# A change to a kernel

A Trainium2 kernel in raw Bass. Each change is traced through the code before it is run; then its result is given, and at the end why.

## The inputs

From the reference program:

~~~python
D_MODEL = 1024
BATCH = 1
SEQ = 2048
DEPTH = 1
CHUNK = 64
N_MIXERS = 3
PLE_DIM = 256
D_FF = 4 * D_MODEL
NORM_EPS = 1e-6
SSM_GROUP = 16
SSM_GROUPS = D_MODEL // SSM_GROUP
SSM_STATE = 64
DT_MIN = 1e-3
DT_MAX = 1e-1
CONV_WIDTH = 3
FOX_HEAD_DIM = 64
FOX_HEADS = D_MODEL // FOX_HEAD_DIM
Q_BLOCK = 128
N_SSM_LAYERS = len(range(0, DEPTH, N_MIXERS))
N_CONV_LAYERS = len(range(1, DEPTH, N_MIXERS))
N_FOX_LAYERS = len(range(2, DEPTH, N_MIXERS))
D_MIX = D_MODEL
EPS = 1e-6
NEG = -1e30
ATT_HEAD_DIM = 64
D_ATT = D_MIX // 4
ATT_HEADS = D_ATT // ATT_HEAD_DIM
ATT_LEFT_CHUNKS = 8
ATT_BAND = (ATT_LEFT_CHUNKS + 1) * CHUNK
MAX_REL = 128
N_REL = 2 * MAX_REL + 1
D_ML = D_MIX // 2
ML_HEADS = 4
ML_HEAD_DIM = D_ML // ML_HEADS
ML_CONV = 4
D_CONV = D_MIX - D_ATT - D_ML
CONV_WIDTH_2 = 31
IN_SIZES = (D_ATT, D_ATT, D_ATT, D_ATT,
            D_ML, D_ML, D_ML, D_ML, D_ML,
            ML_HEADS, ML_HEADS,
            D_CONV, D_CONV, D_CONV)
def setup_inputs(seed=0):
    out = dict(first_inputs(seed))
    for name, value in second_inputs(seed + 1).items():
        if name != "x":
            out[name + "_2"] = value
    return out
def setup_inputs(seed=0):
    import zlib
    import numpy as np
    out = dict(_drawn_inputs(seed))
    spreads = {}
    factors = {'norm_ple': 2.747, 'ssm_lam_re': 8.0, 'ml_b_i_2': 5.173}
    for name, (base, spread) in spreads.items():
        noise = np.random.default_rng([zlib.crc32(name.encode()), seed]).standard_normal(out[name].shape)
        drawn = base * np.exp(spread * noise) if base else spread * noise
        out[name] = __import__('jax').numpy.asarray(drawn.astype(out[name].dtype))
    for name, factor in factors.items():
        out[name] = (out[name] * factor).astype(out[name].dtype)
    return out
~~~

## The kernel

This version passes the check below. Parts that the changes do not touch are left out, as marked.

~~~python
from contextlib import ExitStack
import concourse.bass as bass
from concourse import mybir
ALU = mybir.AluOpType
ACT = mybir.ActivationFunctionType
AX = mybir.AxisListType
F32 = mybir.dt.float32
F32R = mybir.dt.float32r
P = 128
SEQ = 2048
D = 1024
EPS = 1e-6
# ... lines 13 to 17 left out
def tools(nc, ctx):
# ... lines 19 to 23 left out
    def sb(name, shape, dt=F32):
        return ctx.enter_context(nc.sbuf_tensor(name, shape, dt))
    def ps(name, shape):
        return ctx.enter_context(nc.psum_tensor(name, shape, F32))
    def sem(name):
        held.append(nc.alloc_semaphore(name))
        return held[-1]
    return sb, ps, sem
T = 16
NCH = SEQ // T
NP = 32
# ... lines 35 to 40 left out
def s5_setup(nc, env, d, ctx):
    sb, ps, sem = tools(nc, ctx)
    U, Win, ident = env["U"], env["Win"], env["ident"]
    aT, eps = env["aT"], env["eps"]
    prm = sb("s5_prm", [P, 3, NP])
    bc = sb("s5_bc", [P, 4, NP, H])
    gain = sb("s5_gain", [P, NP, H])
# ... lines 48 to 73 left out
    act_prm, sq_done, rms_sqrt = sem("s5_act_prm"), sem("s5_sq_done"), sem("s5_rms_sqrt")
# ... lines 75 to 82 left out
    with nc.Block() as block:
# ... lines 84 to 249 left out
        def _(pool):
# ... lines 251 to 263 left out
            for q in range(NS):
# ... lines 265 to 277 left out
                pool.tensor_tensor(ab[:, 1], abt[:, 0], abt[:, 1], ALU.add).then_inc(ab_ready, 1)
# ... lines 279 to 304 left out
def s5_states(nc, env, d, ctx):
    sb, ps, sem = tools(nc, ctx)
    U, Win, aT, xs = env["U"], env["Win"], env["aT"], env["xs"]
# ... lines 308 to 315 left out
    with nc.Block() as block:
# ... lines 317 to 331 left out
        def _(act):
            for i in range(NP // 2):
                act.wait_ge(x_mm, i + 1)
                act.copy(xs[:, :, 2 * i:2 * i + 2, 1:NCH + 1], psx[i % 4][:]).then_inc(x_copied, 1)
        def scan(eng, chain, js):
# ... lines 337 to 363 left out
            for u in range(1, SU):
                o = [t1[:, r, js, 0:SC] for r in range(2)]
                times(o, [view[r][:, :, :, u - 1] for r in range(2)], ar, ai, [t2[:, r, js, 0:SC] for r in range(2)])
                eng.tensor_tensor(view[0][:, :, :, u], view[0][:, :, :, u], o[0], ALU.add).then_inc(chain, 1)
# ... lines 368 to 370 left out
            for c in range(1, SC):
# ... lines 372 to 374 left out
                eng.tensor_tensor(view[0][:, :, c], view[0][:, :, c], o[0], ALU.add).then_inc(chain, 1)
# ... lines 376 to 383 left out
def s5_outputs(nc, env, d, ctx):
    sb, ps, sem = tools(nc, ctx)
    U, xs, ident = env["U"], env["xs"], env["ident"]
# ... lines 387 to 483 left out
    sb, ps, sem = tools(nc, ctx)
    env["ident"] = ident = sb("ident", [P, P])
    env["eps"] = eps = sb("eps", [P, 1])
# ... lines 487 to 497 left out
def s5_stage(nc, env, d):
    with ExitStack() as stage:
        env["U"] = stage.enter_context(nc.sbuf_tensor("s5_U", [P, 2, 2 * NP, NCH], F32))
        env["aT"] = stage.enter_context(nc.sbuf_tensor("s5_aT", [P, 2, NP], F32))
        with ExitStack() as win:
            env["Win"] = win.enter_context(nc.sbuf_tensor("s5_Win", [P, NP, 2, 2, P], F32, side="right"))
            with ExitStack() as ctx:
                s5_setup(nc, env, d, ctx)
            env["xs"] = stage.enter_context(nc.sbuf_tensor("s5_xs", [P, 2, NP, NCH + 1], F32))
# ... lines 507 to 510 left out
NB = 2
TB = SEQ // NB
KD = D // P
F_GROUPS, F_TILES = 8, 4
N_GLU, N_MLP, N_PLE, N_FM, N_TM = 2 * KD, F_GROUPS * 2 * F_TILES, 2 * KD, 20, 14
# ... lines 516 to 519 left out
N_TILE = TILE_TM + N_TM
JOB_STAT1 = N_GLU
JOB_MLP = JOB_STAT1 + 1
JOB_STAT2 = JOB_MLP + F_GROUPS * (F_TILES + KD)
JOB_PLE = JOB_STAT2 + 1
JOB_STAT3 = JOB_PLE + N_PLE
# ... lines 526 to 530 left out
N_JOB = JOB_TM + sum(TM_JOBS)
# ... lines 532 to 537 left out
before = lambda j, by_act: sum(b == by_act for b in BY_ACT[:j])
# ... lines 539 to 546 left out
N_XADD = KD + KD * F_GROUPS + KD
assert N_TILE % 2 == 0 and N_JOB % 4 == 0
def dense(nc, env, d, ctx):
    sb, ps, sem = tools(nc, ctx)
    ident, eps = env["ident"], env["eps"]
    X = sb("X", [P, KD, TB])
    x_at = nc.sbuf_base - KD * TB * 4
    Tt = sb("Tt", [P, KD, TB])
    t_at = nc.sbuf_base - KD * TB * 4
    AH, AL = sb("AH", [P, KD, TB], F32R), sb("AL", [P, KD, TB], F32R)
    FH, FL = sb("FH", [P, F_TILES, TB], F32R), sb("FL", [P, F_TILES, TB], F32R)
    WR = [sb(f"WR{i}", [P, TB]) for i in range(2)]
    WH = [sb(f"WH{i}", [P, TB], F32R) for i in range(2)]
    WL = [sb(f"WL{i}", [P, TB], F32R) for i in range(2)]
    SG = [sb(f"SG{i}", [P, 2, TB // 2]) for i in range(2)]
    V = [sb(f"V{i}", [P, 2, TB // 2]) for i in range(2)]
    RB = sb("RB", [P, TB])
    ones = sb("ones_d", [P, P])
    cv_n, cu_n = 2 * TB * 4, -(-2 * (C_TAPS - 1 + TB) * 4 // 32) * 32
# ... lines 566 to 571 stand in the diff
    gains = sb("gains", [P, 4, KD])
    gwr = sb("gwr", [P, KD, 8])
    gwh, gwl = sb("gwh", [P, KD, 8], F32R), sb("gwl", [P, KD, 8], F32R)
    GH = [FH[:].rearrange("p a b -> p (a b)").rearrange("p (k n) -> p k n", k=KD), None]
    GL = [FL[:].rearrange("p a b -> p (a b)").rearrange("p (k n) -> p k n", k=KD), None]
    GH[1] = nc.alloc_sbuf_tensor_at("TH", [P, KD, 512], F32R, offset=t_at)[:]
    GL[1] = nc.alloc_sbuf_tensor_at("TL", [P, KD, 512], F32R, offset=t_at + KD * 512 * 4)[:]
    ps4 = [ps(f"ps_job{i}", [P, 2, TB // 2]) for i in range(4)]
    raw_loaded = [sem("raw_loaded0"), sem("raw_loaded1")]
    hi_done, raw_free = sem("w_hi_done"), sem("w_raw_free")
    job_done, sg_done, mix_done, xadd = sem("job_done"), sem("sg_done"), sem("mix_done"), sem("x_added")
    sq_done, acc_done, ln_done, r_done = sem("sq_done"), sem("acc_done"), sem("ln_done"), sem("r_done")
    t_done, ah_done, al_done, xfin = sem("t_done"), sem("ah_done"), sem("al_done"), sem("x_final")
# ... lines 585 to 590 stand in the diff
    halves = lambda v: v.rearrange("p (a b) -> p a b", a=2)
    with nc.Block() as block:
        @block.sync
        def _(sp):
            sp.dma_start(gains[:], d["gains"]).then_inc(ld_g, 16)
            sp.dma_start(gwr[:], d["w_gi"]).then_inc(ld_g, 16)
# ... lines 597 to 605 left out
            with sp.Fori(0, NB) as tb:
                tok = sp.snap(tb * TB, min_val=0, max_val=SEQ - TB)
                for n in range(2):
                    for a, name in ((AH, "y_hi"), (AL, "y_lo")):
                        src = d[name][:, :, bass.ds(sp.snap(tok + n * (TB // 2), min_val=0, max_val=SEQ - TB // 2), TB // 2)]
                        sp.dma_start(a[:, :, n * (TB // 2):(n + 1) * (TB // 2)].bitcast(F32),
                                     src.rearrange("k p n -> p k n")).then_inc(ld_y[n], 16)
                sp.dma_start(X[:], d["x_feat"][:, :, bass.ds(tok, TB)].rearrange("k p n -> p k n")).then_inc(ld_x, 16)
# ... lines 614 to 616 left out
                sp.wait_ge(al_done, 24 * tb + 16)
                sp.dma_start(Tt[:, 0:2], d["p_feat"][:, :, bass.ds(tok, TB)].rearrange("k p n -> p k n")).then_inc(ld_p, 16)
# ... lines 619 to 624 left out
                sp.sem_inc(x_stored, 1)
                sp.wait_ge(st_c, 16 * tb + 16)
                sp.sem_inc(x_stored, 1)
                sp.wait_ge(cu_free, tb + 1)
                sp.sem_inc(x_stored, 1)
                sp.wait_ge(t_done, 24 * tb + 24)
                sp.sem_inc(x_stored, 1)
                sp.wait_ge(job_done, N_JOB * tb + N_JOB)
                sp.sem_inc(x_stored, 1)
        @block.scalar
# ... lines 635 to 640 stand in the diff
                act.wait_ge(raw_loaded[s], 16 * w2 + 16)
                act.copy(dst, WR[s][:]).then_inc(hi_done, 1)
            def whi(w2, s):
                hi(w2, s, WH[s][:])
            act.wait_ge(ld_g, 32)
            act.copy(gwh[:], gwr[:]).then_inc(gh_done, 1)
            for s in range(2):
                whi(0, s)
            with act.Fori(0, NB) as tb:
                job0, w0 = tb * N_JOB, tb * (N_TILE // 2)
# ... lines 651 to 702 stand in the diff
                def ghi(i):
                    g = 0 if i < 2 else (i + 2) // 4
                    c = (i if i < 2 else (i - 2) % 4) * P
                    hi(w0 + (TILE_TM + i) // 2, i % 2, GH[g % 2][:, :, c:c + P])
                def take(j):
                    src, fn = ps4[(JOB_FM + j) % 4][:], ACT.Sigmoid if KINDS[j] in ("c_b", "tm_sigmoid") else ACT.Silu
# ... lines 709 to 714 stand in the diff
                            act.wait_ge(st_out[j % 2], 16 * N_STORE * tb + 16 * ((j - FIRST_V) // 2 + 1))
                            act.activation(V[j % 2][:], src, fn).then_inc(gated, 1)
                def store(j):
                    v = V[j % 2]
                    if BY_ACT[j]:
                        act.wait_ge(gated, N_BY_ACT * tb + (before(j, True) + 2))
                    elif KINDS[j] == "conv":
# ... lines 722 to 729 left out
                    elif KINDS[j] == "gi":
                        n = j - GI_AT
                        dst, src = d["gi"][:, bass.ds(tb * TB + n * (TB // 2), TB // 2)], v[0:8, 0]
                    else:
                        g = [i for i in range(4) if TM_AT + sum(TM_JOBS[:i]) <= j][-1]
                        n = j - TM_AT - sum(TM_JOBS[:g])
                        per = TB // TM_JOBS[g]
                        dst = d["tm"][bass.ds(tb * TB + n * per, per), sum(TM_COLS[:g]):sum(TM_COLS[:g + 1])]
# ... lines 738 to 740 left out
                for j in range(N_COPY):
                    if j < N_FM:
                        act.wait_ge(job_done, job0 + (JOB_FM + j + 1))
# ... lines 744 to 747 left out
                    for g in range(3):
                        if j == TM_AT + sum(TM_JOBS[:g]):
                            act.wait_ge(job_done, job0 + (JOB_FM + j))
# ... lines 751 to 765 left out
        def _(pool):
            pool.memset(ones[:], 1.0 / D).then_inc(ones_set, 1)
            pool.sem_inc(raw_free, 2)
            pool.sem_inc(fl_done, 2)
# ... lines 770 to 778 left out
            with pool.Fori(0, NB) as tb:
                w0 = tb * N_TILE
                def split(i):
                    for k in range(KD):
                        pool.wait_ge(ah_done, 24 * tb + (8 * i + k + 1))
                        pool.tensor_tensor(AL[:, k], Tt[:, k], AH[:, k].bitcast(F32), ALU.subtract).then_inc(al_done, 1)
# ... lines 785 to 787 left out
                split(0)
                with pool.Fori(0, F_GROUPS) as fg:
                    w1 = w0 + fg * (2 * F_TILES) + TILE_MLP
                    for f in range(F_TILES):
                        wlo(w1 + (f + 2), f % 2)
                        pool.wait_ge(fh_done, 32 * tb + 4 * fg + (f + 1))
                        pool.tensor_tensor(halves(FL[:, f]), V[f % 2][:], halves(FH[:, f]).bitcast(F32), ALU.subtract).then_inc(fl_done, 1)
                    for m2 in range(F_TILES):
                        wlo(w1 + (F_TILES + m2 + 2), m2 % 2)
                split(1)
                for k in range(2):
                    pool.wait_ge(ph_done, 2 * tb + k + 1)
                    pool.tensor_tensor(FL[:, k], Tt[:, k], FH[:, k].bitcast(F32), ALU.subtract).then_inc(pl_done, 1)
# ... lines 801 to 803 left out
                split(2)
# ... lines 805 to 810 left out
                    lo(w0 + (TILE_TM + i), i % 2, GL[g % 2][:, :, c:c + P], GH[g % 2][:, :, c:c + P],
                       WR[i % 2][:].rearrange("p (k n) -> p k n", k=KD))
                for s in range(2):
                    wlo(w0 + (N_TILE + s), s)
        @block.vector
# ... lines 816 to 822 stand in the diff
            dve.memset(mx_tail[:], 0.0).then_inc(mc, 1)
            dve.sem_inc(conv_out, 1)
# ... lines 825 to 835 stand in the diff
                        if base == 0:
                            dve.wait_ge(st_out[jj], 16 * N_STORE * tb + 16)
                        dve.tensor_tensor(V[jj][:], ps4[(job + 2 * jj + 1) % 4][:], SG[jj][:], ALU.mult).then_inc(mix_done, 1)
# ... lines 839 to 876 stand in the diff
                    x, out, m0 = MX[:, i % 2], V[j % 2], MC_INC * 8 * tb + MC_INC * i + 1
                    tail = slice(TB, TB + M_TAPS - 1)
                    dve.wait_ge(mc, m0)
                    dve.wait_ge(conv_out, 8 * tb + (i + 1))
                    dve.tensor_copy(halves(x[:, M_TAPS - 1:]), ps4[(JOB_FM + j) % 4][:]).then_inc(copied, 1)
# ... lines 882 to 884 left out
                    for k in range(M_TAPS):
                        xk = halves(x[:, k:k + TB])
                        dve.wait_ge(mc, m0 + (k + 1))
                        if k == 0:
                            step = dve.tensor_scalar(out[:], xk, m_w[:, i, 0:1], m_b[:, i:i + 1], ALU.mult, ALU.add)
                        else:
                            step = dve.scalar_tensor_tensor(out[:], xk, m_w[:, i, k:k + 1], out[:], ALU.mult, ALU.add)
                        step.then_inc(conv_out if k == M_TAPS - 1 else mc, 1)
                    dve.tensor_copy(mx_tail[:, i], x[:, tail]).then_inc(mc, 1)
                def add_tap(n):
                    k, t = n // 2, n % 2
                    xk = CU[:, t, k:k + TB]
                    if k == 0:
                        dve.wait_ge(cu_done, 4 * tb + (3 + t))
                        step = dve.tensor_scalar(CV[:, t], xk, c_w[:, t, 0:1], c_b[:, t:t + 1], ALU.mult, ALU.add)
                    else:
                        dve.wait_ge(tap, N_TAP * tb + (n - 1))
                        step = dve.scalar_tensor_tensor(CV[:, t], xk, c_w[:, t, k:k + 1], CV[:, t], ALU.mult, ALU.add)
# ... lines 903 to 905 left out
                dve.wait_ge(t_done, 24 * tb + 24)
                for t in range(2):
                    dve.tensor_copy(CU[:, t, 0:C_TAPS - 1], cu_tail[:, t]).then_inc(cu_done, 1)
                for j in range(N_COPY):
                    if not BY_ACT[j]:
                        dve.wait_ge(job_done, job0 + (JOB_FM + j + 1))
                    src = ps4[(JOB_FM + j) % 4]
                    if KINDS[j] == "c_a":
                        t = j - C_A.start
                        dve.wait_ge(gated, N_BY_ACT * tb + (t + 2))
                        dve.tensor_tensor(halves(CU[:, t, C_TAPS - 1:]), src[:], SG[t][:], ALU.mult).then_inc(copied, 1)
                        dve.wait_ge(copied, N_BY_DVE * tb + (before(j, False) + 1 + 4))
                        dve.sem_inc(cu_done, 1)
                    elif KINDS[j] == "conv":
                        convolve(j, j - M_QK.start)
                    elif KINDS[j] == "gi":
                        slot_free(j)
                        dve.tensor_copy(V[j % 2][0:8, 0], src[0:8, 0]).then_inc(copied, 1)
                    elif not BY_ACT[j]:
                        slot_free(j)
                        dve.tensor_copy(V[j % 2][:], src[:]).then_inc(copied, 1)
# ... lines 927 to 930 left out
                dve.tensor_copy(cu_tail[:], CU[:, :, TB:]).then_inc(cu_free, 1)
        @block.tensor
        def _(pe):
# ... lines 934 to 940 left out
            def job(slot, k_tiles, wh, wl, ah, al, wait=None, wait_half=None):
                for n in range(2):
                    if wait_half:
                        wait_half(n)
                    t = slice(n * (TB // 2), (n + 1) * (TB // 2))
                    last = product(ps4[slot][:, n], k_tiles,
                                   lambda k: ((wh(k), ah[:, k, t]), (wh(k), al[:, k, t]), (wl(k), ah[:, k, t])),
                                   wait if n == 0 else None)
# ... lines 949 to 958 stand in the diff
                w0 = tb * N_TILE
                with pe.Fori(0, N_GLU // 4) as b:
                    pe.wait_ge(copied, N_BY_DVE * tb + 4)
                    pe.wait_ge(gated, N_BY_ACT * tb + 1)
                    for j in range(4):
                        pe.wait_ge(raw_free, w0 + 4 * b + (j + 3))
                        pe.wait_ge(mix_done if j % 2 else sg_done, 16 * tb + 2 * b + (j // 2 + 1))
                        job(j, KD, *tile(j % 2), AH, AL,
                            wait_half=(lambda n: pe.wait_ge(ld_y[n], 32 * tb + 32)) if j == 0 else None)
                stat(JOB_STAT1 % 4, 32 * tb + 8)
                with pe.Fori(0, F_GROUPS) as fg:
                    w1 = w0 + fg * (2 * F_TILES) + TILE_MLP
                    x1 = N_XADD * tb + KD * fg
# ... lines 972 to 977 stand in the diff
                        if m % 2 == 0:
                            pe.wait_ge(raw_free, w1 + (F_TILES + m // 2 + 3))
                        if m < 4:
                            pe.wait_ge(relu_done, 32 * tb + 4 * fg + (m + 1))
                        else:
                            pe.wait_ge(xadd, x1 + (KD + m - 3 + 2))
                        job((JOB_MLP + F_TILES + m) % 4, F_TILES, *tile(m // 2 % 2, m % 2 * F_TILES), FH, FL,
                            (lambda k: pe.wait_ge(fl_done, 32 * tb + 4 * fg + (k + 1 + 2))) if m == 0 else None)
                stat(JOB_STAT2 % 4, 32 * tb + 16)
# ... lines 987 to 1001 stand in the diff
                        done = before(j - 4, by_act) + 1
                        if by_act:
                            pe.wait_ge(gated, N_BY_ACT * tb + (done + 1))
                        else:
                            pe.wait_ge(copied, N_BY_DVE * tb + (done + 4))
                for j in range(N_FM):
                    pe.wait_ge(raw_free, w0 + (TILE_FM + j + 3))
                    slot_read(j)
                    job((JOB_FM + j) % 4, KD, *tile(j % 2), AH, AL,
                        (lambda k: pe.wait_ge(al_done, 24 * tb + (16 + k + 1))) if j == 0 else None)
                pe.wait_ge(gl_done, 1)
                for n in range(2):
                    t = slice(n * (TB // 2), (n + 1) * (TB // 2))
                    slot_read(GI_AT + n)
                    product(ps4[(JOB_GI + n) % 4][0:8, 0], KD,
                            lambda k: ((gwh[:, k], AH[:, k, t]), (gwh[:, k], AL[:, k, t]), (gwl[:, k], AH[:, k, t]))
                            ).then_inc(job_done, 1)
                c, tiles = TM_AT, 0
                for g in range(4):
# ... lines 1021 to 1023 left out
                    per = TB // P // TM_JOBS[g]
                    for j in range(TM_JOBS[g]):
                        slot_read(c)
                        out = ps4[(JOB_FM + c) % 4][:].rearrange("p a b -> p (a b)")
                        for i in range(per):
                            t = slice((j * per + i) * P, (j * per + i + 1) * P)
                            last = product(out[:, i * n:(i + 1) * n], KD,
                                           lambda k: ((AH[:, k, t], GH[g % 2][:, k, 0:n]), (AL[:, k, t], GH[g % 2][:, k, 0:n]),
                                                      (AH[:, k, t], GL[g % 2][:, k, 0:n])))
                        last.then_inc(job_done, 1)
                        c += 1
A_HEADS, A_DIM = 4, 64
# ... lines 1036 to 1038 left out
WIN = 512 + QB
# ... lines 1040 to 1043 left out
def attention(nc, env, d, ctx):
    sb, ps, sem = tools(nc, ctx)
    ident, eps = env["ident"], env["eps"]
# ... lines 1047 to 1049 left out
    bias = sb("at_bias", [P, A_HEADS, WIN])
    gain = sb("at_gain", [P, 2])
# ... lines 1052 to 1068 left out
    sq_done, ms_done, ln_done, r_done, qk_done = (sem(f"at_{n}_done") for n in ("sq", "ms", "ln", "r", "qk"))
    qs_done, s_done, b_done, n_done, e_done, t_done, p_done, pv_done, rc_done, o_done, x_done, m_done = (
# ... lines 1071 to 1093 left out
    with nc.Block() as block:
        @block.sync
        def _(sp):
            sp.dma_start(qk[:], d["fm"][A_QK].rearrange("k p n -> p k n")).then_inc(ld_qk, 16)
            sp.dma_start(gain[:], d["att_gain"]).then_inc(ld_g, 16)
            sp.dma_start(z[:], d["fm"][A_Z].rearrange("k p n -> p k n")).then_inc(ld_z, 16)
            sp.dma_start(v[:], d["tm"][:, 0:A_HEADS * A_DIM].rearrange("(t p) n -> p t n", p=P)).then_inc(ld_v, 16)
            sp.dma_start(bias[:], d["att_bias"]).then_inc(ld_b, 16)
# ... lines 1102 to 1111 left out
        def _(pool):
            pool.wait_ge(ld_g, 16)
            pool.tensor_scalar(gain[:, 0:1], gain[:, 0:1], A_DIM ** -0.5, None, ALU.mult).then_inc(g_done, 1)
            pool.sem_inc(qs_done, 2)
# ... lines 1116 to 1129 left out
        def _(act):
            act.preload_act_table_set("natural_log_exp_and_others")
            act.wait_ge(ld_qk, 16)
            for i in range(N_NORM):
                t, c = i // NQ4, slice(i % NQ4 * QC, (i % NQ4 + 1) * QC)
                if i >= 2:
                    act.wait_ge(ms_done, i - 1)
                act.activation(sq[:, i % 2], qk[:, t, c], ACT.Square).then_inc(sq_done, 1)
                act.wait_ge(ms_done, i + 1)
                act.activation(lnv[:, i % 2], s_ps[i % 2][:, 0], ACT.Ln, bias=eps[:]).then_inc(ln_done, 1)
                act.wait_ge(ln_done, i + 1)
                if i >= 2:
                    act.wait_ge(qk_done, i - 1)
                act.activation(rr[:, i % 2], lnv[:, i % 2], ACT.Exp, scale=-0.5).then_inc(r_done, 1)
            def weigh(b, s, h, nb):
# ... lines 1145 to 1149 left out
                act.activation(e[:, i, w], sbv[:, i, w], ACT.Exp, bias=ng[:, i:i + 1], accum_out=sm[:, i:i + 1]).then_inc(e_done, 1)
            def copy(b, s, h, nb):
                u = A_HEADS * b + h
                act.wait_ge(t_done, u + 1)
                need(act, pv_done, u - 1)
                act.copy(pT[:, h % 2, 0:nb], t_ps[:, 0:nb * QB].rearrange("p (t n) -> p t n", n=QB)).then_inc(p_done, 1)
            schedule(act, [(1, weigh), (0, copy)])
        @block.vector
        def _(dve):
# ... lines 1159 to 1166 left out
            dve.memset(bias[0:64, :, WIN - 64:WIN], NEG).then_inc(bias_set, 1)
            dve.memset(bias[64:P, :, 0:64], NEG).then_inc(bias_set, 1)
            dve.wait_ge(m_done, 2)
            dve.wait_ge(g_done, 1)
            for i in range(N_NORM):
                t, c = i // NQ4, slice(i % NQ4 * QC, (i % NQ4 + 1) * QC)
                dve.wait_ge(r_done, i + 1)
# ... lines 1174 to 1177 left out
            def scores(b, s, h, nb):
# ... lines 1179 to 1184 left out
                dve.sem_inc(may_add, 1)
                dve.tensor_tensor_reduce(two(sbv[:, i, w]), s_ps[i][:, :, 0:hw], two(bias[:, h, w]), 1.0, -3e38,
                                         ALU.add, ALU.max, accum_out=mx[:, i:i + 1]).then_inc(b_done, 1)
# ... lines 1188 to 1208 left out
        def _(pe):
            pe.wait_ge(blk_set, 8)
            for i in range(N_NORM):
                pe.wait_ge(sq_done, i + 1)
                if i >= 2:
                    pe.wait_ge(ln_done, i - 1)
                pe.matmul(s_ps[i % 2][:, 0], blk[:], sq[:, i % 2], start=True, stop=True).then_inc(ms_done, 1)
# ... lines 1216 to 1225 left out
            def turn(b, s, h, nb):
# ... lines 1227 to 1231 left out
                last.then_inc(t_done, 1)
# ... lines 1233 to 1257 left out
    sb, ps, sem = tools(nc, ctx)
# ... lines 1259 to 1266 left out
def mlstm_prepare(nc, env, d, ctx):
    sb, ps, sem = tools(nc, ctx)
    ident, eps, qk, oz, tok, dec = (env[n] for n in ("ident", "eps", "m_qk", "m_oz", "m_tok", "m_dec"))
# ... lines 1270 to 1276 left out
    ld_g, ld_oz, ld_qk, a_done, v_done = sem("m_ld_g"), sem("m_ld_oz"), sem("m_ld_qk"), sem("m_a_done"), sem("m_v_done")
# ... lines 1278 to 1280 left out
    last = lambda v: by_chunk(v)[:, :, MC - 1]
    with nc.Block() as block:
        @block.sync
        def _(sp):
# ... lines 1285 to 1288 left out
            sp.wait_ge(v_done, 8)
# ... lines 1290 to 1296 left out
        def _(act):
# ... lines 1298 to 1300 left out
            act.activation(rT[:], rB[:], ACT.Abs, bias=bif[:, 1:2]).then_inc(a_done, 1)
            act.wait_ge(a_done, 1)
            act.activation(rT[:], rT[:], ACT.Exp, scale=-1.0).then_inc(a_done, 1)
            act.wait_ge(a_done, 2)
            act.activation(rT[:], rT[:], ACT.Ln, bias=1.0).then_inc(a_done, 1)
            act.wait_ge(v_done, 8)
            act.activation(rB[:], rB[:], ACT.Exp).then_inc(a_done, 1)
            act.activation(rC[:], rC[:], ACT.Exp, scale=-1.0).then_inc(a_done, 1)
            act.wait_ge(v_done, 9)
            act.activation(mp[:], dt[:], ACT.Exp).then_inc(a_done, 1)
            act.wait_ge(v_done, 10)
            act.activation(rE[:], rE[:], ACT.Exp).then_inc(a_done, 1)
# ... lines 1313 to 1319 left out
        def _(dve):
            dve.wait_ge(ld_g, 48)
            dve.tensor_scalar(rA[:], rA[:], bif[:, 0:1], None, ALU.add).then_inc(v_done, 1)
            dve.tensor_scalar(rE[:], rB[:], bif[:, 1:2], 0.0, ALU.add, ALU.min).then_inc(v_done, 1)
            dve.wait_ge(a_done, 3)
            dve.wait_ge(v_done, 2)
            dve.tensor_tensor(rB[:], rE[:], rT[:], ALU.subtract).then_inc(v_done, 1)
            dve.wait_ge(v_done, 3)
            dve.wait_ge(rst_set, 3)
            dve.tensor_tensor_scan(rC[:], rB[:], rA[:], 0.0, ALU.add, ALU.max).then_inc(v_done, 1)
            dve.tensor_tensor_scan(rE[:], rst[:], rB[:], 0.0, ALU.mult, ALU.add).then_inc(v_done, 1)
            dve.memset(mp[:, 0:1], 0.0)
            dve.wait_ge(v_done, 5)
            dve.tensor_copy(mp[:, 1:], by_chunk(rC[:])[:, 0:N_MC - 1, MC - 1]).then_inc(v_done, 1)
            dve.tensor_tensor(rT[:], rE[:], rC[:], ALU.subtract).then_inc(v_done, 1)
# ... lines 1335 to 1361 left out
def mlstm_chunks(nc, env, d, ctx):
    sb, ps, sem = tools(nc, ctx)
    ident, eps, qk, oz, tok, dec = (env[n] for n in ("ident", "eps", "m_qk", "m_oz", "m_tok", "m_dec"))
# ... lines 1365 to 1381 left out
    gain = sb("m_gain", [P, H])
# ... lines 1383 to 1391 left out
    S = {n: sem(f"m_{n}_done") for n in names}
    (ks_done, qp_done, sc_done, am_done, dm_done, s_done, kt_done, sd_done, kw_done, num_done, upd_done, c_done,
     ad_done, den_done, rec_done, h_done, hm_done, sq_done, rn_done, r_done, h2_done, h3_done, x_done, om_done) = S.values()
# ... lines 1395 to 1581 left out
C_TILES = 2
CN = 512
def conv_mixer(nc, env, d, ctx):
    sb, ps, sem = tools(nc, ctx)
    eps = env["eps"]
    z = sb("cv_z", [P, C_TILES, SEQ])
    acc = sb("cv_acc", [P, C_TILES, SEQ])
    par = sb("cv_par", [P, 2, C_TILES])
    ones = sb("cv_ones", [P, P])
# ... lines 1591 to 1594 left out
    mean, xc_done, sq_done, var, ln_done, r_done, y_done, s_done, out_done, st = (
# ... lines 1596 to 1658 left out
def final(nc, env, d, ctx):
    sb, ps, sem = tools(nc, ctx)
# ... lines 1661 to 1673 left out
    with nc.Block() as block:
# ... lines 1675 to 1708 left out
        def _(act):
            def split(c, s):
                act.wait_ge(ld_m[s], 8 * c + (16 - 8 * s))
                act.wait_ge(y_done, c + 1)
                act.copy(mh[:, s], m[:, s]).then_inc(mh_done, 1)
# ... lines 1714 to 1722 left out
        def _(pool):
            pool.sem_inc(ml_done, 2)
            def split(c, s):
                pool.wait_ge(mh_done, c + 1)
                pool.tensor_tensor(ml[:, s], m[:, s], mh[:, s].bitcast(F32), ALU.subtract).then_inc(ml_done, 1)
# ... lines 1728 to 1736 left out
        def _(dve):
            dve.memset(y[:, 0, 0:1], 0.0).then_inc(add_done, 2)
            dve.wait_ge(add_done, 2)
            def add(c, s):
# ... lines 1741 to 1813 left out
    for fg in range(F_GROUPS):
# ... lines 1815 to 1873 left out
~~~

## The check

Each version is built for the chip and then run in the instruction-level simulator with its race detector on. The run must end, and the outputs must be finite and agree with the reference within bounds. A version can fail by a data race, a semaphore race, a deadlock, NaN or inf, wrong values, a read of memory that it has not written, or a refusal by the build. The simulator fills memory that was never written with NaN and refuses most reads of bytes that still belong to an earlier tile.

## Change 1, to the kernel above

~~~diff
--- before.py
+++ after.py
@@ -566,6 +566,7 @@
     CV = nc.alloc_sbuf_tensor_at("CV", [P, 2, TB], F32, offset=x_at)
     CU = nc.alloc_sbuf_tensor_at("CU", [P, 2, C_TAPS - 1 + TB], F32, offset=x_at + cv_n)
     MX = nc.alloc_sbuf_tensor_at("MX", [P, 2, M_TAPS - 1 + TB], F32, offset=x_at + cv_n + cu_n)
+    RB2 = Tt[:, KD - 1]
     cu_tail, mx_tail = sb("cu_tail", [P, 2, C_TAPS - 1]), sb("mx_tail", [P, 8, M_TAPS - 1])
     m_w, m_b = sb("d_mw", [P, 8, M_TAPS]), sb("d_mb", [P, 8])
     c_w, c_b = sb("d_cw", [P, 2, C_TAPS]), sb("d_cb", [P, 2])
@@ -585,6 +586,7 @@
     relu_done, v_done, fh_done, fl_done = sem("relu_done"), sem("v_done"), sem("fh_done"), sem("fl_done")
     ld_x, ld_y, ld_p, ld_g = sem("ld_x"), [sem("ld_y0"), sem("ld_y1")], sem("ld_p"), sem("ld_gains")
     ph_done, pl_done, gh_done, gl_done, ones_set = sem("ph_done"), sem("pl_done"), sem("gh_done"), sem("gl_done"), sem("ones_set")
+    gsc_done, rr_done, ms_done = sem("gsc_done"), sem("rr_done"), sem("ms_done")
     x_stored, gated, conv_out, silu_out = sem("x_stored"), sem("gated"), sem("conv_out"), sem("silu_out")
     mc, tap, cu_done, cu_free, ld_c, st_c, tails_set = (sem(n) for n in ("mc", "tap", "cu_done", "cu_free", "ld_c", "st_c", "tails_set"))
     copied, st_out, st_x = sem("copied"), [sem("st_out0"), sem("st_out1")], sem("st_x")
@@ -635,6 +637,7 @@
         def _(act):
             act.sem_inc(sg_done, 2)
             act.sem_inc(gated, 1)
+            act.sem_inc(v_done, 2)
             for s in range(2):
                 act.sem_inc(st_out[s], 16)
             def hi(w2, s, dst):
@@ -651,52 +654,77 @@
                 def gates(job, tile2, count, b):
                     for j in range(4):
                         act.wait_ge(job_done, job0 + (job + 1 + j) + 4 * b)
-                        if j % 2 == 0:
-                            act.wait_ge(mix_done, 16 * tb + 2 * b + (j // 2 + 1 + (0 if job == 0 else KD)))
+                        if j % 2 == 0 and job:
+                            act.wait_ge(gsc_done, 8 * tb + 2 * b + (j // 2 + 3))
+                            act.activation(SG[j // 2][:], SG[j // 2][:], ACT.Sigmoid).then_inc(sg_done, 1)
+                        elif j % 2 == 0:
+                            act.wait_ge(mix_done, 16 * tb + 2 * b + (j // 2 + 1))
                             act.activation(SG[j // 2][:], ps4[(job + j) % 4][:], ACT.Sigmoid).then_inc(sg_done, 1)
                         whi(w0 + 2 * b + (tile2 + j // 2 + 1), j % 2)
-                def norm(i, job, xs):
+                def squares(n, k, count, gain=None):
+                    act.wait_ge(xadd, N_XADD * tb + (2 + count))
+                    if n % 8 >= 2 or n > 17:
+                        act.wait_ge(acc_done, 32 * tb + (n - 1))
+                    scale = {} if gain is None else {"scale": gain}
+                    act.activation(V[n % 2][:], halves(X[:, k]), ACT.Square, **scale).then_inc(sq_done, 1)
+                def inverse_rms(job, n, out):
+                    act.wait_ge(job_done, job0 + (job + 1))
+                    act.activation(SG[0][:], ps4[job % 4][:], ACT.Ln, bias=eps[:]).then_inc(ln_done, 1)
+                    act.wait_ge(ln_done, 4 * tb + n)
+                    act.activation(out, SG[0][:], ACT.Exp, scale=-0.5).then_inc(r_done, 1)
+                def norm(i, job, count, used):
                     act.preload_act_table_set("natural_log_exp_and_others")
                     for k in range(KD):
-                        xs(k)
-                        if k >= 2:
-                            act.wait_ge(acc_done, 32 * tb + (8 * i + k - 1))
-                        act.activation(V[k % 2][:], halves(X[:, k]), ACT.Square).then_inc(sq_done, 1)
-                    act.wait_ge(job_done, job0 + (job + 1))
-                    act.activation(SG[0][:], ps4[job % 4][:], ACT.Ln, bias=eps[:]).then_inc(ln_done, 1)
-                    act.wait_ge(ln_done, 4 * tb + (i + 1))
-                    act.activation(SG[1][:], SG[0][:], ACT.Exp, scale=-0.5).then_inc(r_done, 1)
+                        if i == 1 and k == 0:
+                            act.wait_ge(fl_done, 32 * tb + (4 * F_GROUPS + 2))
+                        squares(8 * i + k, k, count + (k + 1 if i else max(k + 1, KD - 1 + k % 2)))
+                        if k == 0:
+                            act.wait_ge(job_done, job0 + used)
+                        hi_part(i, k)
+                    inverse_rms(job, i + 1, halves(RB[:]))
+                def hi_part(i, k):
+                    act.wait_ge(t_done, 24 * tb + (8 * i + k + 1))
+                    act.copy(AH[:, k], Tt[:, k]).then_inc(ah_done, 1)
+                def last_norms():
+                    act.preload_act_table_set("natural_log_exp_and_others")
+                    for k in range(KD):
+                        count = KD * F_GROUPS + KD
+                        squares(16 + 2 * k, k, count + max(k + 1, KD - 1))
+                        squares(17 + 2 * k, k, count + KD, gains[:, 2, k:k + 1])
+                    inverse_rms(JOB_STAT3, 3, SG[1][:])
+                    act.wait_ge(ms_done, tb + 1)
+                    act.activation(V[1][:], V[0][:], ACT.Ln, bias=eps[:]).then_inc(ln_done, 1)
+                    act.wait_ge(ln_done, 4 * tb + 4)
+                    act.activation(V[1][:], V[1][:], ACT.Exp, scale=-0.5).then_inc(r_done, 1)
                 def split(i):
                     for k in range(KD):
-                        act.wait_ge(t_done, 24 * tb + (8 * i + k + 1))
-                        act.copy(AH[:, k], Tt[:, k]).then_inc(ah_done, 1)
+                        hi_part(i, k)
                 with act.Fori(0, N_GLU // 4) as b:
                     gates(0, 0, N_GLU, b)
-                norm(0, JOB_STAT1, lambda k: act.wait_ge(xadd, N_XADD * tb + (2 + KD)))
-                split(0)
+                norm(0, JOB_STAT1, 0, N_GLU)
                 with act.Fori(0, F_GROUPS) as fg:
                     w1 = w0 + fg * F_TILES + TILE_MLP // 2
                     for f in range(F_TILES):
                         n = 32 * tb + 4 * fg + f
                         act.wait_ge(job_done, job0 + fg * (F_TILES + KD) + (JOB_MLP + f + 1))
-                        act.wait_ge(v_done, n + 1)
-                        act.activation(SG[f % 2][:], ps4[(JOB_MLP + f) % 4][:], ACT.Relu).then_inc(relu_done, 1)
                         whi(w1 + (f // 2 + 1), f % 2)
+                        act.wait_ge(relu_done, n + 1)
+                        act.wait_ge(fl_done, n + 1)
+                        act.activation(V[f % 2][:], SG[f % 2][:], ACT.Square).then_inc(v_done, 1)
                         act.wait_ge(v_done, n + 3)
                         act.copy(halves(FH[:, f]), V[f % 2][:]).then_inc(fh_done, 1)
                     for m2 in range(F_TILES):
                         act.wait_ge(job_done, job0 + fg * (F_TILES + KD) + (JOB_MLP + F_TILES + 2 * m2 + 2))
                         whi(w1 + (F_TILES + m2) // 2 + 1, m2 % 2)
-                norm(1, JOB_STAT2, lambda k: act.wait_ge(xadd, N_XADD * tb + (2 + KD * F_GROUPS + k + 1)))
-                split(1)
+                norm(1, JOB_STAT2, KD * F_GROUPS, JOB_MLP + (F_GROUPS - 1) * (F_TILES + KD) + F_TILES)
                 act.wait_ge(ld_p, 16 * tb + 16)
                 for k in range(2):
                     act.copy(FH[:, k], Tt[:, k]).then_inc(ph_done, 1)
                 with act.Fori(0, N_PLE // 4) as b:
                     gates(JOB_PLE, TILE_PLE // 2, N_PLE, b)
-                norm(2, JOB_STAT3, lambda k: act.wait_ge(xadd, N_XADD * tb + (2 + N_XADD)))
-                norm(3, JOB_STAT3 + 1, lambda k: act.wait_ge(xfin, 8 * tb + (k + 1)))
+                last_norms()
                 split(2)
+                act.wait_ge(xfin, 8 * tb + 8)
                 act.dma_start(d["x2"][:, :, bass.ds(tb * TB, TB)].rearrange("k p n -> p k n"), X[:]).then_inc(st_x, 16)
                 tok = bass.ds(tb * TB, TB)
                 flat = lambda v: v.rearrange("p a b -> p (a b)")
@@ -709,6 +737,7 @@
                     if BY_ACT[j]:
                         act.wait_ge(job_done, job0 + (JOB_FM + j + 1))
                         if KINDS[j] == "c_b":
+                            act.wait_ge(xfin, 8 * tb + 8)
                             act.wait_ge(t_done, 24 * tb + 24)
                             act.activation(SG[j][:], src, fn).then_inc(gated, 1)
                         else:
@@ -816,7 +845,7 @@
         def _(dve):
             dve.memset(V[0][:, 0, 0:1], 0.0).then_inc(mix_done, 2)
             dve.memset(V[0][:, 0, 1:2], 0.0).then_inc(xadd, 2)
-            dve.memset(V[0][:, 0, 2:3], 0.0).then_inc(v_done, 2)
+            dve.sem_inc(gsc_done, 2)
             dve.memset(V[0][:, 0, 3:4], 0.0).then_inc(copied, 4)
             dve.wait_ge(copied, 4)
             dve.memset(cu_tail[:], 0.0).then_inc(tails_set, 1)
@@ -825,11 +854,18 @@
             dve.wait_ge(tails_set, 1)
             dve.wait_ge(ld_c, 64)
             dve.wait_ge(ld_g, 32)
+            dve.tensor_tensor(gains[:, 3], gains[:, 2], gains[:, 3], ALU.mult).then_inc(tails_set, 1)
+            dve.wait_ge(tails_set, 2)
             with dve.Fori(0, NB) as tb:
                 job0 = tb * N_JOB
                 def mix(job, base, b):
                     for jj in range(2):
                         m = 2 * b + jj
+                        if base:
+                            dve.wait_ge(r_done, 4 * tb + 2)
+                            dve.wait_ge(job_done, job0 + 4 * b + (job + 2 * jj + 1))
+                            dve.wait_ge(mix_done, 16 * tb + 2 * b + (KD + jj + 1))
+                            dve.tensor_tensor(SG[jj][:], ps4[(job + 2 * jj) % 4][:], halves(RB[:]), ALU.mult).then_inc(gsc_done, 1)
                         dve.wait_ge(sg_done, 16 * tb + (base % 16) + m + 3)
                         dve.wait_ge(job_done, job0 + 4 * b + (job + 2 * jj + 2))
                         dve.wait_ge(xadd, N_XADD * tb + m + (1 + (KD * F_GROUPS + KD if base else 0)))
@@ -839,38 +875,63 @@
                         dve.wait_ge(mix_done, 16 * tb + (base % 16) + m + 3)
                         xm = X[:, bass.ds(m, 1), :].rearrange("p o (a n) -> p (o a) n", a=2)
                         dve.tensor_tensor(xm, xm, V[jj][:], ALU.add).then_inc(xadd, 1)
-                def norm(i, out, done, count):
-                    a0 = 32 * tb + 8 * i
+                def add_up(n, acc):
+                    dve.wait_ge(sq_done, 32 * tb + (n + 1))
+                    first = n % 8 == 0 if n < 16 else n < 18
+                    if first:
+                        dve.tensor_copy(acc, V[n % 2][:]).then_inc(acc_done, 1)
+                    else:
+                        dve.wait_ge(acc_done, 32 * tb + n)
+                        dve.tensor_tensor(acc, acc, V[n % 2][:], ALU.add).then_inc(acc_done, 1)
+                def norm(i, count):
                     for k in range(KD):
-                        dve.wait_ge(sq_done, a0 + (k + 1))
-                        if k:
-                            dve.wait_ge(acc_done, a0 + k)
-                            dve.tensor_tensor(halves(RB[:]), halves(RB[:]), V[k % 2][:], ALU.add).then_inc(acc_done, 1)
-                        else:
-                            dve.tensor_copy(halves(RB[:]), V[0][:]).then_inc(acc_done, 1)
-                    dve.wait_ge(r_done, 4 * tb + (i + 1))
+                        dve.wait_ge(xadd, N_XADD * tb + (2 + count + k + 1))
+                        dve.tensor_scalar(Tt[:, k], X[:, k], gains[:, i, k:k + 1], None, ALU.mult).then_inc(t_done, 1)
+                        add_up(8 * i + k, halves(RB[:]))
+                def last_norms():
+                    for n in range(16, 32):
+                        add_up(n, halves(RB2) if n % 2 else halves(RB[:]))
+                    dve.wait_ge(r_done, 4 * tb + 3)
+                    dve.wait_ge(acc_done, 32 * tb + 32)
+                    dve.tensor_tensor(V[0][:], SG[1][:], SG[1][:], ALU.mult).then_inc(rr_done, 1)
+                    dve.wait_ge(rr_done, 2 * tb + 1)
+                    dve.wait_ge(job_done, job0 + (JOB_STAT3 + 2))
+                    dve.tensor_tensor(V[0][:], ps4[(JOB_STAT3 + 1) % 4][:], V[0][:], ALU.mult).then_inc(ms_done, 1)
+                    dve.wait_ge(r_done, 4 * tb + 4)
+                    dve.wait_ge(ms_done, tb + 1)
+                    dve.tensor_tensor(V[0][:], V[1][:], SG[1][:], ALU.mult).then_inc(rr_done, 1)
+                    dve.wait_ge(rr_done, 2 * tb + 2)
                     for k in range(KD):
-                        dve.scalar_tensor_tensor(halves(out[:, k]), halves(X[:, k]), gains[:, i, k:k + 1], SG[1][:],
-                                                 ALU.mult, ALU.mult).then_inc(done, 1)
+                        dve.scalar_tensor_tensor(halves(Tt[:, k]), halves(X[:, k]), gains[:, 3, k:k + 1], V[0][:],
+                                                 ALU.mult, ALU.mult).then_inc(t_done, 1)
+                    for k in range(KD):
+                        dve.wait_ge(t_done, 24 * tb + (16 + k + 1))
+                        dve.scalar_tensor_tensor(halves(X[:, k]), halves(X[:, k]), gains[:, 2, k:k + 1], SG[1][:],
+                                                 ALU.mult, ALU.mult).then_inc(xfin, 1)
                 with dve.Fori(0, N_GLU // 4) as b:
                     dve.wait_ge(ld_x, 16 * tb + 16)
                     mix(0, 0, b)
-                norm(0, Tt, t_done, 0)
+                norm(0, 0)
                 with dve.Fori(0, F_GROUPS) as fg:
                     for f in range(F_TILES):
                         n = 32 * tb + 4 * fg + f
-                        dve.wait_ge(relu_done, n + 1)
-                        dve.wait_ge(fl_done, n + 1)
-                        dve.tensor_tensor(V[f % 2][:], SG[f % 2][:], SG[f % 2][:], ALU.mult).then_inc(v_done, 1)
+                        dve.wait_ge(r_done, 4 * tb + 1)
+                        dve.wait_ge(job_done, job0 + fg * (F_TILES + KD) + (JOB_MLP + f + 1))
+                        dve.wait_ge(v_done, n + 1)
+                        dve.scalar_tensor_tensor(SG[f % 2][:], ps4[(JOB_MLP + f) % 4][:], 0.0, halves(RB[:]),
+                                                 ALU.max, ALU.mult).then_inc(relu_done, 1)
                     for m in range(KD):
                         dve.wait_ge(job_done, job0 + fg * (F_TILES + KD) + (JOB_MLP + F_TILES + m + 1))
                         xm = halves(X[:, m])
                         dve.tensor_tensor(xm, xm, ps4[(JOB_MLP + F_TILES + m) % 4][:], ALU.add).then_inc(xadd, 1)
-                norm(1, Tt, t_done, 0)
+                dve.wait_ge(relu_done, 32 * tb + 32)
+                dve.wait_ge(al_done, 24 * tb + 8)
+                norm(1, KD * F_GROUPS)
                 with dve.Fori(0, N_PLE // 4) as b:
                     mix(JOB_PLE, KD, b)
-                norm(2, X, xfin, 0)
-                norm(3, Tt, t_done, 0)
+                dve.wait_ge(gsc_done, 8 * tb + 10)
+                dve.wait_ge(al_done, 24 * tb + 16)
+                last_norms()
                 def slot_free(j):
                     dve.wait_ge(st_out[j % 2], 16 * N_STORE * tb + 16 * ((j - FIRST_V) // 2 + 1))
                 def convolve(j, i):
@@ -949,10 +1010,10 @@
                 last.then_inc(job_done, 1)
             def tile(s, at=0):
                 return (lambda k: WH[s][:, (at + k) * P:(at + k + 1) * P]), (lambda k: WL[s][:, (at + k) * P:(at + k + 1) * P])
-            def stat(slot, count):
+            def stat(slot, count, acc=RB[:]):
                 pe.wait_ge(acc_done, count)
                 for n in range(2):
-                    last = pe.matmul(ps4[slot][:, n], ones[:], halves(RB[:])[:, n], start=True, stop=True)
+                    last = pe.matmul(ps4[slot][:, n], ones[:], acc[:, n * (TB // 2):(n + 1) * (TB // 2)], start=True, stop=True)
                 last.then_inc(job_done, 1)
             pe.wait_ge(ones_set, 1)
             with pe.Fori(0, NB) as tb:
@@ -972,6 +1033,8 @@
                     for f in range(F_TILES):
                         pe.wait_ge(raw_free, w1 + (f + 3))
                         pe.wait_ge(xadd, x1 + (f + 5 + 2))
+                        if (JOB_MLP + f) % 4 == JOB_STAT1 % 4:
+                            pe.wait_ge(r_done, 4 * tb + 1)
                         job((JOB_MLP + f) % 4, KD, *tile(f % 2), AH, AL,
                             (lambda k: pe.wait_ge(al_done, 24 * tb + (k + 1))) if f == 0 else None)
                     for m in range(KD):
@@ -987,15 +1050,20 @@
                 with pe.Fori(0, N_PLE // 4) as b:
                     for j in range(4):
                         pe.wait_ge(raw_free, w0 + 4 * b + (TILE_PLE + j + 3))
-                        pe.wait_ge(mix_done if j % 2 else sg_done, 16 * tb + 2 * b + (KD + j // 2 + 1))
+                        if (JOB_PLE + j) % 4 == JOB_STAT2 % 4:
+                            pe.wait_ge(r_done, 4 * tb + 2)
+                        if j % 2:
+                            pe.wait_ge(mix_done, 16 * tb + 2 * b + (KD + j // 2 + 1))
+                        else:
+                            pe.wait_ge(gsc_done, 8 * tb + 2 * b + (j // 2 + 1))
                         if j % 2:
                             pe.wait_ge(pl_done, 2 * tb + 2)
                             job((JOB_PLE + j) % 4, 2, *tile(j % 2), FH, FL)
                         else:
                             job((JOB_PLE + j) % 4, KD, *tile(j % 2), AH, AL,
                                 (lambda k: pe.wait_ge(al_done, 24 * tb + (8 + k + 1))) if j == 0 else None)
-                stat(JOB_STAT3 % 4, 32 * tb + 24)
-                stat((JOB_STAT3 + 1) % 4, 32 * tb + 32)
+                stat(JOB_STAT3 % 4, 32 * tb + 31)
+                stat((JOB_STAT3 + 1) % 4, 32 * tb + 32, RB2)
                 def slot_read(j):
                     if j >= 4:
                         by_act = BY_ACT[j - 4]
~~~

### Trace

1. Hunks in order.
 - RB2 names Tt[:, 7].
 - New semaphores gsc_done, rr_done, ms_done; ACT presets v_done by 2.
 - ACT: gates split by job; squares, inverse_rms, a norm with AH copies inside, last_norms; relu becomes Square of SG; xfin waits before the X store and before c_b.
 - DVE: gsc_done preset 2; gains[:, 3] becomes gain 2 times gain 3; mix scales by RB; norm writes Tt = X*gain early; MLP computes max(ps, 0)*RB into SG; last_norms.
 - PE: stat takes acc; r_done waits for stat slots; PLE waits gsc_done; last stats at 31 and 32.

2. Algebra. AH/AL now hold x*gain without r. MLP computes max(ps, 0)*r, equal to relu(ps*r) since r > 0, then squares it. The PLE gate is sigmoid(ps*r). The last pair is y = x*g2*r and ms = r²*mean((x*g2)²); `scale=gains[:, 2, k:k+1]` gives that square. Tt = x*(g2*g3)*(r2*r), X = x*g2*r. gains[:, 3] is multiplied once, outside the loop, after `ld_g` 32 and before its first use. The values agree.

3. xadd counts, preset 2. After GLU: 2+8. norm(0) k waits 2+k+1. ACT square k=0 waits 2+7, so m=6 has read V[0]; k=1 waits 2+8, so m=7 has read V[1]. norm(1) waits 2+64+k+1, of a total 2+8+64: k=0 at 67, already reached by program order on DVE. last_norms starts at 2+72+7 for n=16 and 2+80 for n=17, which frees V[0] and V[1] again. These match the buffers.

4. sq_done and acc_done. Squares per tb are 8+8+16 = 32, matching the stride. n=2 waits acc_done 1, n=8 waits none but has fl_done 32tb+34, which is all 32 FL subtractions plus the preset 2. n=18 waits acc_done 17, so V[0] of n=16 is read. n=24 has n%8 = 0, yet `n > 17` makes it wait. Even n ends at 30, acc_done 31, matching `stat(..., 31)` on RB; n=31 gives 32 for RB2.

5. Can norm(0) overwrite AH while GLU reads it? The k=0 pass waits job_done job0+16 before hi_part. In norm(1), used = 17+84+4 = 105, and the last AH reader in MLP is job 104. Pool writes AL only after ah_done. Both are ordered.

6. Who else holds Tt? At tb=1, Tt overlays TH/TL of the previous block. DVE has waited on this block's GLU job_done, and the Trainium skill's TensorE page states matmuls complete in program order, so the old reads are over. norm(1) waits al_done 24tb+8. RB2 is written after al_done 24tb+16. The p_feat load touches only Tt[:, 0:2]; PE waits pl_done before its PLE jobs, and DVE waits on those jobs, so Pool's read is over before Tt[0] is rewritten. Tt[7] is rewritten only after job_done JOB_STAT3+2, when PE has read RB2.

7. RB. ACT writes r into RB after the stat's job_done, which followed acc_done. DVE reads it after r_done 4tb+1 or 4tb+2. The next accumulation is preceded by relu_done 32tb+32 and, later, gsc_done 8tb+10 (preset 2 plus 8). No overlap remains.

8. MLP ring. DVE tile n waits v_done n+1: with preset 2, this means square n-2 finished, so SG is free. At n=0 r_done 1 also covers the Exp read of SG[0]. ACT square n waits relu_done n+1 and fl_done n+1, then v_done n+3 for its own square. At n=33 (tb=1, f=1): 34, 34, 36, with totals 2+34 = 36. The ACT FH copy follows job_done of the previous group's eight down jobs. whi moving ahead of the square still follows the same job_done.

9. PSUM slots. JOB_STAT1 = 16, slot 0; MLP f=3 is job 20, slot 0, and waits r_done 1. Jobs 17 to 19 use slots 1 to 3, whose GLU readers finished before acc_done 8. m<4 reuse waits relu_done, now given by the DVE reader. JOB_STAT2 = 113, slot 1; JOB_PLE = 114, so j=3 gets slot 1 and waits r_done 2. Slots 2, 3 and 0 held m=5, 6, 7, all added before acc_done 16. JOB_STAT3 = 130, slots 2 and 3; FM jobs landing there have waited al_done, which descends from t_done, r_done 3 and ms_done. No bank is shared live.

10. PLE handshake. For m=0: PE waits gsc_done 8tb+1, DVE writes SG after mix_done 16tb+9, increments to 3; ACT waits 8tb+3, raises sg_done to 2+8+1; DVE waits 16tb+8+0+3. For b=3, jj=1: PE waits 8, ACT waits 10, DVE mix_done 16. Count closes. PE's even job precedes its odd job and neither needs the latter's result, so no cycle.

11. Does norm deadlock between ACT and DVE? DVE: t_done k, then sq_done k+1. ACT: square k, then t_done k+1. t_done k+1 precedes DVE's wait, and acc_done lags two squares. PE's f=3 wait on r_done follows its own stat. No cycle appears.

12. Tail. V[0] = SG1² after acc_done 32; rr_done 2tb+1; ms_done tb+1; ACT writes V[1], whose last DVE read was acc 32, waited by DVE before ms_done. r_done 4 orders DVE's rewrite of V[0] after ACT's Ln. X writes wait t_done per k; the store and c_b's SG write wait xfin 8tb+8, the latter protecting SG[1]. V's first FM use descends from al_done 24. CU overlays X; the lines that order it after the store are left out, but the store itself now waits xfin.

13. Legality. `scalar_tensor_tensor` has one PSUM tensor input, and the PSUM products likewise. Outputs are fp32 in SBUF; the [P, 1] scale on ACTIVATE is supported. RB2 sliced to 512 columns matches RB[:]. Only three semaphores and no storage are added.

14. Weighing. No fault was met. The riskiest new access is RB2 inside Tt, held between the second split and the final Tt; al_done 24tb+16 and job_done JOB_STAT3+2 close it. The next risk is SG[1] against c_b, closed by the xfin wait. The forecast is a pass, with residual doubt from left-out X-alias lines.

Verdict before the run: it passes the check (chance of passing: 85 in 100).

### Result

The version passed the check.

## Why change 1 passed

A near version failed with a data race:

~~~text
RaceCondition: Single-core race (core 0)
WRITE(V0) without proper synchronization with prior op READ(V0) which is DVE instruction #467, but this WRITE is only synchronized with DVE instructions through #464.
Prior Instruction I-4729 : DVE TensorTensor out=[dt.float32@X_set:R[DVE_tmp_4734][[8192, 128], [1, 1024]]] in=[dt.float32@X_set:R[DVE_tmp_4734][[8192, 128], [1, 1024]], dt.float32@V0_set:[[1024, 128], [1, 1024]]] op=AluOpType.add  update:S[x_added]++1
[cut]
~~~

From that version to this one:

~~~diff
--- before.py
+++ after.py
@@ -676,5 +676,7 @@
                     act.preload_act_table_set("natural_log_exp_and_others")
                     for k in range(KD):
-                        squares(8 * i + k, k, count + k + 1)
+                        if i == 1 and k == 0:
+                            act.wait_ge(fl_done, 32 * tb + (4 * F_GROUPS + 2))
+                        squares(8 * i + k, k, count + (k + 1 if i else max(k + 1, KD - 1 + k % 2)))
                         if k == 0:
                             act.wait_ge(job_done, job0 + used)
@@ -687,7 +689,7 @@
                     act.preload_act_table_set("natural_log_exp_and_others")
                     for k in range(KD):
-                        count = KD + KD * F_GROUPS + k + 1
-                        squares(16 + 2 * k, k, count)
-                        squares(17 + 2 * k, k, count, gains[:, 2, k:k + 1])
+                        count = KD * F_GROUPS + KD
+                        squares(16 + 2 * k, k, count + max(k + 1, KD - 1))
+                        squares(17 + 2 * k, k, count + KD, gains[:, 2, k:k + 1])
                     inverse_rms(JOB_STAT3, 3, SG[1][:])
                     act.wait_ge(ms_done, tb + 1)
@@ -715,5 +717,4 @@
                         act.wait_ge(job_done, job0 + fg * (F_TILES + KD) + (JOB_MLP + F_TILES + 2 * m2 + 2))
                         whi(w1 + (F_TILES + m2) // 2 + 1, m2 % 2)
-                act.wait_ge(fl_done, 32 * tb + (4 * F_GROUPS + 2))
                 norm(1, JOB_STAT2, KD * F_GROUPS, JOB_MLP + (F_GROUPS - 1) * (F_TILES + KD) + F_TILES)
                 act.wait_ge(ld_p, 16 * tb + 16)
~~~

The easiest place to break is the hand-over of V from DVE to ACT after each gated mix. `dve.tensor_tensor(xm, xm, V[jj][:], ALU.add)` reads V[0] for even m and V[1] for odd m, with m=6 and m=7 last, and raises xadd, which starts at 2. ACT's first squares then overwrite V[0] and V[1].

The near version waited only for `count + k + 1`. In norm(0) at tb=0 its first square therefore needed xadd 3, the m=0 add, while the m=6 add could still be reading V[0]. In last_norms its first square into V[1] needed 75 where 82 covers m=7.

The message names a WRITE(V0) against a DVE add that reads V0 with a register-indexed X, which fits the mix add. It does not print the writer; an ACT square is the likely one, in norm(0).

This version waits `max(k + 1, KD - 1 + k % 2)`: xadd 9 for V[0] and 10 for V[1]. In last_norms `count + max(k + 1, KD - 1)` and `count + KD` give 81 and 82.

The deciding rule comes from the message and the code: a wait must cover the buffer's last reader as well as the producer of X[:, k]. The moved fl_done wait still precedes norm(1)'s first square.

On a chip. No chip run of this version is shown, and a pass in the simulator leaves that open.

The trace in hindsight. Step 3 decided it: its 2+7 and 2+8 are exactly the counts that cover m=6 and m=7. One phrase there is false: "k=0 at 67, already reached by program order on DVE". At tb=0, 67 is 2+8+57, the m=0 add of the last MLP group. It is reached when that add completes; issue order does not supply it. The other counts recomputed here hold, among them 105, 34/34/36 and 11 for sg_done. Step 14 ranked RB2 as the riskiest access, whereas the near run failed on V0, which step 3 had closed. Step 12 rests partly on left-out lines for CU over X; the result clears that doubt for the simulator only.

To carry over. When squares are started earlier by per-tile counts on the data they read, check separately that the count also covers the last reader of the scratch buffer they overwrite, here the m=6 and m=7 adds from V[0] and V[1].
